# A change to a kernel

A Trainium2 kernel in raw Bass. Each change is traced through the code before it is run; then its result is given, and at the end why.

## The inputs

From the reference program:

~~~python
D_MODEL = 1024
BATCH = 1
SEQ = 512
DEPTH = 1
HEAD_DIM = 64
NSA_HEADS = 8
NSA_KV_GROUPS = 2
NSA_HPG = NSA_HEADS // NSA_KV_GROUPS
CMP_BLOCK = 32
CMP_STRIDE = 16
CMP_HIDDEN = 256
SEL_BLOCK = 64
SEL_TOPK = 16
NSA_WINDOW = 512
Q_BLOCK = 128
FORCE_SCORE = 1e6
DIL_GROUPS = ((128, 1), (512, 4), (2048, 16))
DIL_HPG = 4
DIL_HEADS = DIL_HPG * len(DIL_GROUPS)
DIL_BLOCK = 128
D_FF = -(-8 * D_MODEL // (3 * 256)) * 256
NSA_Q = NSA_HEADS * HEAD_DIM
NSA_KV = 3 * 2 * NSA_KV_GROUPS * HEAD_DIM
NSA_GATE = NSA_HEADS * 3
DIL_QKV = 3 * DIL_HEADS * HEAD_DIM
MERGE_GATE = 2 * D_MODEL
IN_SPLITS = tuple(int(c) for c in np.cumsum([NSA_Q, NSA_KV, NSA_GATE, DIL_QKV]))
D_IN = NSA_Q + NSA_KV + NSA_GATE + DIL_QKV + MERGE_GATE
NSA_OUT = NSA_HEADS * HEAD_DIM
DIL_OUT = DIL_HPG * HEAD_DIM
N_ALIBI = NSA_HEADS + DIL_HEADS
EPS = 1e-6
NEG_INF = -1e30
TINY = 1e-30
kernel_name = "hybrid_nsa_dilated_alibi_trunk"
_drawn_inputs = setup_inputs
def setup_inputs(seed: int = 0) -> dict:
    key = jax.random.key(seed)
    ks = jax.random.split(key, 16)
    def nrm(k, shape, fan):
        return jax.random.normal(k, shape, jnp.float32) * (fan ** -0.5)
    def gain(k, shape):
        return 1.0 + 0.01 * jax.random.normal(k, shape, jnp.float32)
    return {
        "x": jax.random.normal(ks[0], (BATCH, SEQ, D_MODEL), jnp.float32),
        "norm_mix": gain(ks[1], (DEPTH, D_MODEL)),
        "w_in": nrm(ks[2], (DEPTH, D_MODEL, D_IN), D_MODEL),
        "pe_k": 0.1 * jax.random.normal(ks[3], (DEPTH, CMP_BLOCK, HEAD_DIM), jnp.float32),
        "pe_v": 0.1 * jax.random.normal(ks[4], (DEPTH, CMP_BLOCK, HEAD_DIM), jnp.float32),
        "w_ck1": nrm(ks[5], (DEPTH, CMP_BLOCK * HEAD_DIM, CMP_HIDDEN), CMP_BLOCK * HEAD_DIM),
        "w_ck2": nrm(ks[6], (DEPTH, CMP_HIDDEN, HEAD_DIM), CMP_HIDDEN),
        "w_cv1": nrm(ks[7], (DEPTH, CMP_BLOCK * HEAD_DIM, CMP_HIDDEN), CMP_BLOCK * HEAD_DIM),
        "w_cv2": nrm(ks[8], (DEPTH, CMP_HIDDEN, HEAD_DIM), CMP_HIDDEN),
        "w_up_nsa": nrm(ks[9], (DEPTH, NSA_OUT, D_MODEL), NSA_OUT),
        "w_up_dil": nrm(ks[10], (DEPTH, DIL_OUT, D_MODEL), DIL_OUT),
        "w_out": nrm(ks[11], (DEPTH, D_MODEL, D_MODEL), D_MODEL),
        "norm_ffn": gain(ks[12], (DEPTH, D_MODEL)),
        "w_ffn_in": nrm(ks[13], (DEPTH, D_MODEL, 2 * D_FF), D_MODEL),
        "w_ffn_out": nrm(ks[14], (DEPTH, D_FF, D_MODEL), D_FF),
        "norm_final": gain(ks[15], (D_MODEL,)),
    }
def setup_inputs(seed=0):
    import zlib
    import numpy as np
    out = dict(_drawn_inputs(seed))
    spreads = {}
    factors = {'norm_mix': 8.0, 'pe_k': 8.0, 'pe_v': 10.514, 'norm_ffn': 33.077, 'norm_final': 32.717}
    for name, (base, spread) in spreads.items():
        noise = np.random.default_rng([zlib.crc32(name.encode()), seed]).standard_normal(out[name].shape)
        drawn = base * np.exp(spread * noise) if base else spread * noise
        out[name] = __import__('jax').numpy.asarray(drawn.astype(out[name].dtype))
    for name, factor in factors.items():
        out[name] = (out[name] * factor).astype(out[name].dtype)
    return out
~~~

## The kernel

This version passes the check below. Parts that the changes do not touch are left out, as marked.

~~~python
from contextlib import ExitStack
import concourse.bass as bass
from concourse import mybir
F32 = mybir.dt.float32
F32R = mybir.dt.float32r
I32 = mybir.dt.int32
ALU = mybir.AluOpType
ACT = mybir.ActivationFunctionType
AX = mybir.AxisListType
P = 128
D = 1024
S = 512
KC = D // P
TT = S // P
HD = 64
NH = 8
# ... lines 17 to 26 left out
QSCALE = HD ** -0.5
SLOPE = [2.0 ** (-8.0 * k / 20) for k in range(1, 21)]
SLOPE_DIL = [SLOPE[0:4], SLOPE[4:8], SLOPE[16:20]]
SLOPE_NSA = SLOPE[8:16]
# ... lines 31 to 33 left out
U_CMP, U_QB, U_KB, U_VB, U_QA, U_KA, U_VA, U_GM, U_UP, U_WO, U_IN, U_OUT = 0, 1, 4, 7, 10, 12, 13, 14, 22, 26, 30, 52
# ... lines 35 to 39 left out
Q_OFF = [0, 128, 384, 768]
# ... lines 41 to 52 left out
def schedule():
# ... lines 54 to 91 left out
    for n in range(2 * NH):
# ... lines 93 to 97 left out
        if n % 2 == 0 and n < 2 * NH - 2:
# ... lines 99 to 134 left out
def trunk(nc, x, norm_mix, w_in, pe_k, pe_v, w_ck1, w_ck2, w_cv1, w_cv2, w_up_nsa, w_up_dil,
          w_out, norm_ffn, w_ffn_in, w_ffn_out, norm_final, out, scratch):
    with ExitStack() as ctx:
        def sem(name):
            return ctx.enter_context(nc.semaphore(name))
        def at(name, shape, offset, dt=F32):
            return nc.alloc_sbuf_tensor_at(name, [P, *shape], dt, offset=offset)
        A = BASE
        E = A + 32768
# ... lines 144 to 147 left out
        G = Dd + 36864
        H = G + 4 * 4400
# ... lines 150 to 167 left out
        nbias = at("nsa_bias", [2, S], H + 14464)
# ... lines 169 to 173 left out
        sp = [at("probs0", [1280], E), at("probs1", [1280], E + 8192)]
        cbias = at("cmp_bias", [TT, NH, CMP], H + 4096)
# ... lines 176 to 178 left out
        dist = at("dist", [S], G + 512, I32)
        cmask = at("cmask", [S], G + 2560)
# ... lines 181 to 195 left out
        gate = at("gate", [TT, NH * 3], G + 15552)
        st = at("st", [4, 8], G + 15936)
        ust = at("ust", [2, 4, TT], G + 16064)
# ... lines 199 to 205 left out
        rrow = at("rrow", [S], H + 12288)
        rdiag = at("r_diag", [TT, P], H + 8192)
        ones = at("ones", [P], G + 17024)
        rhalf = at("rhalf", [2, TT], H + 14368)
        ctmp = at("cmp_tmp", [2, S], Fo)
        ya = at("ya", [4, S], H)
        yb = at("yb", [2, S], H + 8192)
        sc = at("cmp_p", [TT, NH, CMP], H)
        th = at("tanh_h", [4 * 2 * CMP], H + 4096)
        mhi, mlo = nhi, nlo
        x2 = at("x2", [TT, D], C)
        hhi, hlo = (at(f"h_{k}", [KC, S], Dd + o, F32R) for k, o in (("hi", 0), ("lo", 16384)))
        mt = at("merge_tmp", [2, 3, S], Fo - 2048)
        actt = at("act_t", [FT, S], A)
        ahi, alo = (at(f"a_{k}", [2, 2, S], A + 45056 + o, F32R) for k, o in (("hi", 0), ("lo", 8192)))
        tg = at("tanh_g", [2, S], A + 61440)
        tm = at("gate_mul", [2, S], A + 65536)
        gfin = at("gfin", [D], G + 512)
        sq = at("square", [D], H)
        gs = at("gate_scaled", [2, S], H + 4096)
        xg = at("xg", [TT, D], Dd)
        ps = [ctx.enter_context(nc.psum_tensor(f"bank{i}", [P, 512], F32)) for i in range(8)]
        x_in = [sem(f"x_in{i}") for i in range(TT)]
        rows_in, w2_in, gfin_in, x2_in = sem("rows_in"), sem("w2_in"), sem("gfin_in"), sem("x2_in")
        wck_in = [sem("wck_k_in"), sem("wck_v_in")]
        raw_full = [sem("raw_full0"), sem("raw_full1")]
        hi_done, lo_done, w_used = sem("hi_done"), sem("lo_done"), sem("w_used")
        pool_step, consts_ready = sem("pool_step"), sem("consts_ready")
        dve_step = sem("dve_step")
        rows_turned, cvec_ready = sem("rows_turned"), sem("cvec_ready")
        ss_ready, n_turned, n_hi, n_lo = (sem(k) for k in ("ss_ready", "n_turned", "n_hi", "n_lo"))
        first_raw, first_hi, first_lo = (sem(k) for k in ("first_raw", "first_hi", "first_lo"))
        r_ready, rdiag_ready, r_spread, rrow_ready, ones_ready = (
            sem(k) for k in ("r_ready", "rdiag_ready", "r_spread", "rrow_ready", "ones_ready"))
        cmp_tile_evac, rhalf_ready = sem("cmp_tile_evac"), sem("rhalf_ready")
        tile_ready, tile_evac_act, tile_evac_dve = (sem(k) for k in ("tile_ready", "tile_evac_act", "tile_evac_dve"))
        gm_tanh = sem("gm_tanh")
        cmp_tile_ready, blk_zeroed, blk_same, blk_cross, h_ready, h_tanh, hs_ready = (
            sem(k) for k in ("cmp_tile_ready", "blk_zeroed", "blk_same", "blk_cross", "h_ready",
                              "h_tanh", "hs_ready"))
        kv_ready, kv_evac = sem("kv_ready"), sem("kv_evac")
        v_rows_out = [sem("v_rows1_out"), sem("v_rows2_out")]
        v_rows_in = [sem("v_rows1_in"), sem("v_rows2_in")]
        ds_ready, ds_max, ds_exp, dstat_out, dstat_in, de_sub, de_exp, dw_ready, dw_out, dw_in = (
            sem(k) for k in ("ds_ready", "ds_max", "ds_exp", "dstat_out", "dstat_in", "de_sub", "de_exp",
                             "dw_ready", "dw_out", "dw_in"))
        dp_ready, dt_ready, dt_evac_act, dt_evac_dve, do_ready, do_evac = (
            sem(k) for k in ("dp_ready", "dt_ready", "dt_evac_act", "dt_evac_dve", "do_ready", "do_evac"))
# ... lines 254 to 259 stand in the diff
            sem(k) for k in ("s_ready", "s_max", "s_exp", "p_ready", "t_ready", "t_hi", "t_lo",
                             "o_ready", "y_half", "y_evac"))
        q_hi, q_lo, k_hi, k_lo, v_hi, v_lo = (sem(k) for k in ("q_hi", "q_lo", "k_hi", "k_lo", "v_hi", "v_lo"))
        y_hi, y_lo = sem("y_hi"), sem("y_lo")
        ab_ready, m_sum, m_hi, m_lo = (sem(k) for k in ("ab_ready", "m_sum", "m_hi", "m_lo"))
        wo_ready, x2_sum, x2_ss, h_turned, h_hi, h_lo = (
            sem(k) for k in ("wo_ready", "x2_sum", "x2_ss", "h_turned", "h_hi", "h_lo"))
        gu_ready, g_scaled, gu_tanh, gt_mul, gu_free = (
            sem(k) for k in ("gu_ready", "g_scaled", "gu_tanh", "gt_mul", "gu_free"))
        a_hi, a_lo, fo_ready, x3_sum, x3_ss, fin_ready, out_done = (
            sem(k) for k in ("a_hi", "a_lo", "fo_ready", "x3_sum", "x3_ss", "fin_ready", "out_done"))
        xg_ready, r3_ready, last_ready = (sem(k) for k in ("xg_ready", "r3_ready", "last_ready"))
        def slot_view(ring, u, k, n):
            return ring[u % 2][:, 0:k * n].rearrange("p (k n) -> p k n", k=k)
        def unit_used(u):
            if u == U_CMP:
                return cmp_tile_ready, 2
            if u < U_UP:
                return tile_ready, LAST_TILE[u] - 1
            if u < U_WO:
                return ab_ready, 2 * (u - U_UP) + 2
            if u < U_IN - 1:
                return w_used, u - U_WO + 1
            return wo_ready, 2 * TT
        def rows_of(g):
            return slice(HD * g, HD * g + HD)
        def v_columns(b, g):
            return va[:, :, 128 * b + HD * g:128 * b + HD * g + HD]
        v_rows = [nc.dram_tensor(f"v_rows{g}", (S, 256), F32, kind="Internal").ap() for g in (1, 2)]
        def blk_part(eng, a, g, s):
            rows = slice(HD * s, HD * s + HD)
            src = ctmp[HD * g:HD * g + HD, a, :].rearrange("p (s q c) -> p s q c", s=2, q=8)[:, s]
            code = cvec[rows, 16 + PP * a:32 + PP * a].rearrange("p (b q) -> p b q", q=8)
            for b in range(2):
                ins = eng.tensor_tensor(
                    blk[a][rows, 8 * b:8 * b + 8, g, 0:31], src[:, :, b:b + 31],
                    code[:, b, :].unsqueeze(2).to_broadcast([HD, 8, 31]), ALU.add)
            return ins
        block = ctx.enter_context(nc.Block())
        @block.sync
        def _(sp_):
            w_in_v = w_in[0].rearrange("(k p) n -> p k n", p=P)
            def load(u):
                if u >= 2:
                    sp_.wait_ge(lo_done, u - 1)
                full = raw_full[u % 2]
                if u < U_UP:
                    dst = slot_view(raw, u, KC, VA_N if u == U_VA else 256)
# ... lines 308 to 376 left out
            sp_.wait_ge(o_ready, 16)
# ... lines 378 to 404 left out
                    sp_.wait_ge(fin_ready, t + 1)
                else:
                    sp_.wait_ge(last_ready, 1)
                sp_.dma_start(out[0, P * t:P * t + P, :], xg[:, t, :]).then_inc(out_done, 16)
            sp_.wait_ge(out_done, 16 * TT)
        @block.gpsimd
        def _(pool):
            steps = [0]
            def link(ins):
                steps[0] += 1
                ins.then_inc(pool_step, 1)
                pool.wait_ge(pool_step, steps[0])
            link(pool.memset(ident[:], 0.0))
            pool.affine_select(out=ident[:], in_=ident[:], compare_op=ALU.not_equal, fill=1.0, base=0,
                               pattern=[[-1, P]], channel_multiplier=1).then_inc(consts_ready, 1)
            pool.iota(dist[:], [[-1, S]], base=384, channel_multiplier=1).then_inc(consts_ready, 1)
            link(pool.memset(cmask[:], 0.0))
            link(pool.affine_select(out=cmask[:], in_=cmask[:], compare_op=ALU.is_ge, fill=NEG, base=384,
                                    pattern=[[-1, S]], channel_multiplier=1))
            pool.affine_select(out=mask0[:], in_=cmask[:, 256:512], compare_op=ALU.is_ge, fill=NEG, base=0,
                               pattern=[[1, 256]], channel_multiplier=-1).then_inc(consts_ready, 1)
            pool.iota(distc[:], [[P, TT], [-16, CMP]], base=-31, channel_multiplier=1).then_inc(consts_ready, 1)
            link(pool.memset(maskc[:], 0.0))
            pool.affine_select(out=maskc[:], in_=maskc[:], compare_op=ALU.is_ge, fill=NEG, base=-31,
                               pattern=[[P, TT], [-16, CMP]], channel_multiplier=1).then_inc(consts_ready, 1)
            pool.memset(ones[:], 1.0).then_inc(ones_ready, 1)
            pool.wait_ge(n_turned, KC)
            pool.memset(blk[0][:], 0.0).then_inc(blk_zeroed, 1)
            pool.memset(blk[1][:], 0.0).then_inc(blk_zeroed, 1)
            pool.wait_ge(blk_zeroed, 2)
            for a in range(2):
                pool.wait_ge(cmp_tile_evac, a + 1)
                for g in range(2):
                    ins = blk_part(pool, a, g, g)
                ins.then_inc(blk_same, 1)
            def stack_vc(g):
                for r in range(4):
                    rows = slice(CMP * r, CMP * r + CMP)
                    ins = pool.tensor_copy(vcst[rows, r, HD:2 * HD], vc[rows, g, :])
                ins.then_inc(vc_hi, 1)
                pool.wait_ge(vc_hi, g + 1)
                for r in range(4):
                    rows = slice(CMP * r, CMP * r + CMP)
                    ins = pool.tensor_tensor(vcst[rows, r, 0:HD], vc[rows, g, :],
                                             vcst[rows, r, HD:2 * HD].bitcast(F32), ALU.subtract)
                ins.then_inc(vc_ready, 1)
            pool.wait_ge(cbias_ready, 1)
            pool.wait_ge(kv_evac, 2)
# ... lines 453 to 460 stand in the diff
                                   ALU.subtract).then_inc(m_lo, 1)
            pool.wait_ge(gfin_in, 16)
            pool.wait_ge(h_lo, 2 * TT)
            for t in range(3):
                pool.wait_ge(x3_sum, 2 * t + 2)
                pool.tensor_tensor(xg[:, t, :], x2[:, t, :], gfin[:], ALU.mult).then_inc(xg_ready, 1)
        @block.scalar
        def _(act):
            def split_hi(u):
                act.wait_ge(raw_full[u % 2], raw_count(u))
                if u >= 2:
                    act.wait_ge(*unit_used(u - 2))
                n = unit_parts(u)[1]
                act.copy(whi[u % 2][:, 0:n], raw[u % 2][:, 0:n]).then_inc(hi_done, 1)
            for row, src in ((0, norm_mix[0]), (8, norm_ffn[0])):
                act.dma_start(crows[row:row + 8, :], src.rearrange("(a b) -> a b", b=P)).then_inc(rows_in, 16)
            for row, src in ((16, pe_k), (32, pe_v)):
                act.dma_start(crows[row:row + PP, :],
                              src[0].rearrange("(a two) d -> a (two d)", two=2)).then_inc(rows_in, 16)
            act.wait_ge(first_raw, 16)
            act.copy(whi[0][:, 0:1024], raw[0][:, 0:1024]).then_inc(first_hi, 1)
            for t in range(TT):
                act.wait_ge(x_in[t], 16)
                if t >= 2:
                    act.wait_ge(ss_ready, t - 1)
                act.activation(xsq[:, t % 2, :], xs[:, t, :], ACT.Square,
                               accum_out=st[:, 0, t:t + 1]).then_inc(ss_ready, 1)
            act.wait_ge(cvec_ready, 1)
            def turned_hi(k):
                act.wait_ge(n_turned, k + 1)
                act.activation(nhi[:, k, :], ps[k % 4][:], ACT.Copy, scale=cvec[:, k:k + 1]).then_inc(n_hi, 1)
            for k in range(5):
                turned_hi(k)
            act.wait_ge(raw_full[0], 16)
            act.copy(whi[0][:, 1024:2048], raw[0][:, 1024:2048]).then_inc(hi_done, 1)
            for k in range(5, KC):
                turned_hi(k)
            def tile(n):
                u, a = TILES[n]
                if a == 0:
                    split_hi(u + 1)
                if u == U_CMP:
                    return
                b = ps[TILE_BANK[n]]
                if u >= U_GM:
                    act.wait_ge(tile_evac_dve, evac_count(n))
                    f = 2 * (u - U_GM) + a
                    act.activation(gm[:, f, :], gm[:, f, :], ACT.Tanh, scale=0.5).then_inc(gm_tanh, 1)
                elif by_act(n):
# ... lines 510 to 512 left out
                    if u == U_VA:
                        act.activation(gate[:, a, :], b[:, 256:VA_N], ACT.Tanh, scale=rhalf[:, 0, a:a + 1]).then_inc(gate_tanh, 1)
# ... lines 515 to 517 left out
                    act.activation(dst, b[:, 0:256], ACT.Copy, scale=st[:, 3, a:a + 1]).then_inc(tile_evac_act, 1)
            def cmp_hidden():
                act.wait_ge(h_ready, 1)
                act.activation(th[:], ps[2][:, 0:256], ACT.Tanh, scale=0.5).then_inc(h_tanh, 1)
            def exps(buf, cuts, bias, sums, done):
                for i, (a, b) in enumerate(cuts):
                    ins = act.activation(buf[:, a:b], buf[:, a:b], ACT.Exp, scale=-1.0, bias=bias[i], accum_out=sums[i])
                ins.then_inc(done, 1)
            def nsa_exps(n):
                act.wait_ge(s_max, n + 1)
                exps(sp[n % 2], [(Q_OFF[i], Q_OFF[i] + P * (i + 1)) for i in range(TT)],
                     [ust[:, n % 2, 0, i:i + 1] for i in range(TT)],
                     [ust[:, n % 2, 1, i:i + 1] for i in range(TT)], s_exp)
# ... lines 531 to 541 left out
            for job, n in SCHEDULE:
# ... lines 543 to 582 left out
                elif job == "split_v":
                    if n >= 2:
                        act.wait_ge(o_ready, 5 + n)
# ... lines 586 to 590 left out
                elif job == "turn":
                    if n:
                        act.wait_ge(o_ready, n)
# ... lines 594 to 602 left out
                elif job == "out" and n % 2:
                    act.wait_ge(o_ready, n + 1)
# ... lines 605 to 616 left out
            for t in range(TT):
                for half in range(2):
                    act.wait_ge(h_turned, 2 * t + half + 1)
                    for k in range(4 * half, 4 * half + 4):
                        ins = act.activation(hhi[:, k, P * t:P * t + P], ps[2 * t + half][:, P * (k % 4):P * (k % 4) + P],
                                             ACT.Copy, scale=cvec[:, 8 + k:9 + k])
# ... lines 623 to 633 left out
            def tanh_gate(i, s):
                act.wait_ge(g_scaled, i * 2 + (s + 1))
                act.wait_ge(gt_mul, i * 2 + (s + 1))
                act.activation(tg[:, s, :], gs[:, s, :], ACT.Tanh, scale=0.5).then_inc(gu_tanh, 1)
# ... lines 638 to 659 left out
            def final_scale(t):
                act.wait_ge(xg_ready, t + 1)
                act.wait_ge(r3_ready, t // 2 + 1)
                act.activation(xg[:, t, :], xg[:, t, :], ACT.Copy, scale=st[:, 3, t:t + 1]).then_inc(fin_ready, 1)
# ... lines 664 to 671 left out
        def _(dve):
            steps = [0]
            def link(ins):
                steps[0] += 1
                ins.then_inc(dve_step, 1)
                dve.wait_ge(dve_step, steps[0])
# ... lines 678 to 682 left out
            def rsqrt(ss, v, y, t1, done=None):
                link(dve.tensor_scalar(v, ss, 1.0 / D, EPS, ALU.mult, ALU.add))
                link(dve.tensor_scalar(t1.bitcast(I32), v.bitcast(I32), 1, None, ALU.logical_shift_right))
                link(dve.tensor_scalar(y.bitcast(I32), t1.bitcast(I32), -1.0, float(0x5F3759DF), ALU.mult, ALU.add))
                for step in range(3):
                    link(dve.tensor_tensor(t1, y, y, ALU.mult))
                    link(dve.scalar_tensor_tensor(out=t1, in0=t1, scalar=-0.5, in1=v, op0=ALU.mult, op1=ALU.mult))
                    last = dve.scalar_tensor_tensor(out=y, in0=t1, scalar=1.5, in1=y, op0=ALU.add, op1=ALU.mult)
# ... lines 691 to 693 left out
                    else:
                        link(last)
            def r_diagonal(norm):
                ins = dve.tensor_tensor(rdiag[:], ident[:].unsqueeze(1).to_broadcast([P, TT, P]),
                                        st[:, 3, 0:4].unsqueeze(2).to_broadcast([P, TT, P]), ALU.mult)
                ins.then_inc(rdiag_ready, 1)
            def spread_r(norm, bank):
                dve.wait_ge(r_spread, norm + 1)
                dve.tensor_copy(rrow[:], ps[bank][:]).then_inc(rrow_ready, 1)
                dve.wait_ge(rrow_ready, norm + 1)
            dve.wait_ge(rows_turned, 1)
            dve.tensor_copy(cvec[:], ps[4][:, 0:48]).then_inc(cvec_ready, 1)
            dve.wait_ge(cvec_ready, 1)
            dve.wait_ge(first_hi, 1)
            dve.tensor_tensor(wlo[0][:, 0:1024], raw[0][:, 0:1024], whi[0][:, 0:1024].bitcast(F32),
                              ALU.subtract).then_inc(first_lo, 1)
            for k in range(KC):
                dve.wait_ge(n_hi, k + 1)
                dve.scalar_tensor_tensor(out=nlo[:, k, :], in0=ps[k % 4][:], scalar=cvec[:, k:k + 1],
                                         in1=nhi[:, k, :].bitcast(F32), op0=ALU.mult, op1=ALU.subtract).then_inc(n_lo, 1)
                if k == 4:
                    dve.wait_ge(hi_done, 1)
                    dve.tensor_tensor(wlo[0][:, 1024:2048], raw[0][:, 1024:2048], whi[0][:, 1024:2048].bitcast(F32),
                                      ALU.subtract).then_inc(lo_done, 1)
            dve.wait_ge(ss_ready, TT)
            rsqrt(st[:, 0, 0:4], st[:, 0, 4:8], st[:, 3, 0:4], st[:, 3, 4:8], (r_ready, 1))
            dve.wait_ge(consts_ready, 1)
            r_diagonal(0)
            dve.tensor_scalar(rhalf[:, 0, :], st[:, 3, 0:4], 0.5, None, ALU.mult).then_inc(rhalf_ready, 1)
            def turned_lo(lo, hi, bank, gain, t, half, done):
                for k in range(4 * half, 4 * half + 4):
                    ins = dve.scalar_tensor_tensor(
                        out=lo[:, k, P * t:P * t + P], in0=bank[:, P * (k % 4):P * (k % 4) + P],
                        scalar=gain[:, k:k + 1], in1=hi[:, k, P * t:P * t + P].bitcast(F32),
                        op0=ALU.mult, op1=ALU.subtract)
                ins.then_inc(done, 1)
            def dil_bias():
                dve.wait_ge(consts_ready, 5)
                m2i = mask2[:].bitcast(I32)
                link(dve.tensor_scalar(m2i, dist[:, 384:512], 3, None, ALU.bitwise_and))
                link(dve.tensor_scalar(mask2[:], m2i, 0.0, NEG, ALU.is_gt, ALU.mult))
                link(dve.tensor_tensor(mask2[:], mask2[:], cmask[:, 384:512], ALU.add))
                for h in range(4):
                    for g, (a, b, mask) in enumerate(((0, 256, mask0[:]), (256, 384, cmask[:, 384:512]), (384, 512, mask2[:]))):
                        ins = dve.scalar_tensor_tensor(
                            out=dbias[:, h, a:b], in0=dist[:, 512 - (b - a):512],
                            scalar=-SLOPE_DIL[g][h] * min(DIL[g], 4), in1=mask, op0=ALU.mult, op1=ALU.add)
                link(ins)
            def cmp_bias():
                for h in range(NH):
# ... lines 744 to 752 stand in the diff
                    split_lo(u + 1)
                if u == U_CMP:
                    if a == 0:
                        spread_r(0, 0)
                    dve.wait_ge(cmp_tile_ready, a + 1)
                    dst = ctmp[:, a, :].rearrange("p (s q c) -> p c q s", s=2, q=8)
                    src, row = (v.rearrange("p (c q s) -> p c q s", q=8, s=2) for v in (ps[4 + a][:], rrow[:]))
                    dve.tensor_tensor(dst, src, row, ALU.mult).then_inc(cmp_tile_evac, 1)
                elif u == U_VA:
                    dve.wait_ge(gate_tanh, a + 1)
                    dve.tensor_scalar(gate[:, a, :], gate[:, a, :], 0.5, 0.5, ALU.mult, ALU.add).then_inc(gate_ready, 1)
                elif not by_act(n):
                    dve.wait_ge(tile_ready, n - 1)
                    src, row = ps[TILE_BANK[n]][:], rrow[:]
                    if u < U_VB:
                        g = (u - U_QB) % 3
                        dst = (qb if u < U_KB else kb)[:, 2 * g + a, :]
                        if g:
                            dst = dst.rearrange("p (r t) -> p r t", r=4)
                            src, row = (v.rearrange("p (t r) -> p r t", r=4) for v in (src, row))
                    elif u < U_KA:
                        dst = qa[:, 2 * (u - U_QA) + a, :]
                    elif u == U_KA:
                        if a == 0:
                            dve.wait_ge(v_rows_in[0], 16)
                        dst = ka[:, a, :]
                    else:
                        dst = gm[:, 2 * (u - U_GM) + a, :]
                    scale = QSCALE if u < U_KB or U_QA <= u < U_KA else 1.0
                    dve.scalar_tensor_tensor(out=dst, in0=src, scalar=scale, in1=row,
                                             op0=ALU.mult, op1=ALU.mult).then_inc(tile_evac_dve, 1)
                    if u == U_QB:
                        if a == 0:
                            dve.wait_ge(blk_zeroed, 2)
                            dve.wait_ge(cmp_tile_evac, 2)
                        for g in range(2):
                            ins = blk_part(dve, a, g, 1 - g)
                        ins.then_inc(blk_cross, 1)
            def cmp_hidden():
                dve.wait_ge(h_tanh, 1)
                dve.scalar_tensor_tensor(out=hs[:].rearrange("p a b -> p (a b)"), in0=th[:], scalar=1.0,
                                         in1=ps[2][:, 0:256], op0=ALU.add, op1=ALU.mult).then_inc(hs_ready, 1)
                dil_bias()
            def cmp_kv():
                link(dve.memset(kc[:], 0.0))
                dve.wait_ge(kv_ready, 1)
                for g in range(2):
                    rows, cols = slice(HD * g, HD * g + HD), slice(CMP * g, CMP * g + CMP)
                    ins = dve.tensor_scalar(kc[rows, cols], ps[3][rows, cols], 0.5, None, ALU.mult)
                ins.then_inc(kv_evac, 1)
# ... lines 803 to 810 stand in the diff
                h = 2 * (n // 6) + hh
                dve.wait_ge(ds_ready, n + 1)
                if n >= 6:
                    dve.wait_ge(dt_ready, 2 * (n - 6) + 2)
                for i in range(TT):
                    a, b = dil_cuts(g)[i]
                    bank, c = B_PLACE[i] if g == 0 else (0, P * i)
                    base = (0, 256, 384)[g]
                    end = base + (256 if g == 0 else P)
                    ins = dve.tensor_tensor_reduce(
                        dp[:, hh, a:b], ps[bank][:, c:c + b - a], dbias[:, h, end - (b - a):end], -1.0, -NEG,
                        ALU.add, ALU.min, dm[:, g, i, hh:hh + 1])
                ins.then_inc(ds_max, 1)
            def dil_merge(half):
                dve.wait_ge(ds_exp, 6 * half + 6)
                dve.wait_ge(dstat_in, 32 * half + 32)
                stat = [dm[:, 0, :, :], tok[:, :, 0, :], tok[:, :, 1, :]]
                link(dve.tensor_tensor(dmx[:, 0], stat[0][:, :, 0:2], stat[1][:, :, 0:2], ALU.min))
                link(dve.tensor_tensor(dmx[:, 1], stat[2][:, :, 0:2], dmx[:, 0], ALU.min))
                for g in range(NG):
                    ins = dve.tensor_tensor(de[:, g], dmx[:, 1], stat[g][:, :, 0:2], ALU.subtract)
                ins.then_inc(de_sub, 1)
                dve.wait_ge(de_exp, half + 1)
                for g in range(NG):
                    link(dve.tensor_tensor(dz[:, g], stat[g][:, :, 2:4], de[:, g], ALU.mult))
                link(dve.tensor_tensor(dmx[:, 0], dz[:, 0], dz[:, 1], ALU.add))
                link(dve.tensor_tensor(dmx[:, 1], dz[:, 2], dmx[:, 0], ALU.add))
                link(dve.reciprocal(dmx[:, 2], dmx[:, 1]))
                if half:
                    dve.wait_ge(dw_out, 32)
                for g in range(NG):
                    ins = dve.tensor_tensor(dw[:, g], de[:, g], dmx[:, 2], ALU.mult)
                ins.then_inc(dw_ready, 1)
                dil_scale(6 * half)
                dil_scale(6 * half + 1)
            def dil_scale(n):
                m = n % 6
                g, hh = m // 2, m % 2
                if m == 0:
                    dve.wait_ge(dw_ready, n // 6 + 1)
                if m == 2:
                    dve.wait_ge(dw_in, 32 * (n // 6) + 32)
                for i, (a, b) in enumerate(dil_cuts(g)):
                    w = dw[:, 0, i, hh:hh + 1] if g == 0 else dwl[:, g - 1, i, hh:hh + 1]
                    ins = dve.tensor_scalar(dp[:, hh, a:b], dp[:, hh, a:b], w, None, ALU.mult)
                ins.then_inc(dp_ready, 1)
            def dil_turn(n):
                if 1 <= n % 6 < 5:
# ... lines 859 to 864 left out
            def dil_out(n):
# ... lines 866 to 873 left out
                else:
                    dve.wait_ge(do_evac, n - 1)
                    yv = y.rearrange("p (t r) -> p r t", r=4)
                    dve.tensor_tensor(yv, o.rearrange("p (r t) -> p r t", r=4), yv, ALU.add).then_inc(do_evac, 1)
            def cmp_scores():
                dve.wait_ge(cs_ready, 1)
                dve.wait_ge(cbias_ready, 1)
                for i in range(TT):
                    dst, bias = (v[:, i].rearrange("p (g j) n -> p j g n", g=2) for v in (sc, cbias))
                    src = ps[i // 2][:, 256 * (i % 2):256 * (i % 2) + 256].rearrange("p (j g n) -> p j g n", j=4, g=2)
                    ins = dve.tensor_tensor(dst, src, bias, ALU.add)
                ins.then_inc(cs_added, 1)
                dve.wait_ge(cs_added, 1)
                s3 = sc[:].rearrange("p i h n -> p (i h) n")
                link(dve.tensor_reduce(cst[:, 0], s3, AX.X, ALU.max))
                link(dve.tensor_scalar(cst[:, 0], cst[:, 0], NEG / 10, None, ALU.max))
                dve.tensor_tensor(s3, s3, cst[:, 0].unsqueeze(2).to_broadcast([P, 32, CMP]),
                                  ALU.subtract).then_inc(cs_sub, 1)
            def cmp_scale():
                s3 = sc[:].rearrange("p i h n -> p (i h) n")
                dve.wait_ge(cs_exp, 1)
                link(dve.tensor_reduce(cst[:, 1], s3, AX.X, ALU.add))
                link(dve.tensor_scalar(cst[:, 1], cst[:, 1], TINY, None, ALU.max))
                link(dve.reciprocal(cst[:, 0], cst[:, 1]))
                dve.wait_ge(gate_ready, TT)
                c0 = cst[:, 0].rearrange("p (i h) -> p i h", i=TT)
                g0 = gate[:].rearrange("p i (h b) -> p i h b", b=3)
                link(dve.tensor_tensor(cst[:, 1].rearrange("p (i h) -> p i h", i=TT), c0, g0[:, :, :, 0], ALU.mult))
                dve.tensor_tensor(s3, s3, cst[:, 1].unsqueeze(2).to_broadcast([P, 32, CMP]),
                                  ALU.mult).then_inc(cp_ready, 1)
            def cmp_turn():
                for g in range(2):
                    dve.wait_ge(pc_hi_ready, g + 1)
                    dve.tensor_tensor(pclo[g][:], ps[g][:], pchi[g][:].bitcast(F32), ALU.subtract).then_inc(pc_lo_ready, 1)
            def split_q(h):
                rows, others = rows_of(h // 4), rows_of(1 - h // 4)
                dve.wait_ge(q_hi, h + 1)
                dve.tensor_tensor(qst[h % 2][others, :], qa[rows, h % 4, :], qst[h % 2][rows, :].bitcast(F32),
                                  ALU.subtract).then_inc(q_lo, 1)
            def split_k(m):
                rows = rows_of(m // 2)
                dve.wait_ge(k_hi, m + 1)
                for half in range(2):
                    ins = dve.tensor_tensor(kst[rows_of(half), m % 2, 1, :], ka[rows, m % 2, :],
                                            kst[rows, m % 2, 0, :].bitcast(F32), ALU.subtract)
                ins.then_inc(k_lo, 1)
            def split_v(m):
                v = vst[m % 2]
                dve.wait_ge(v_hi, m + 1)
                dve.tensor_tensor(v[:, :, 0:HD], v_columns(m % 2, m // 2), v[:, :, HD:2 * HD].bitcast(F32),
                                  ALU.subtract).then_inc(v_lo, 1)
            def scores(n):
                dve.wait_ge(s_ready, n + 1)
                if n == 0:
# ... lines 928 to 933 stand in the diff
                    ins = dve.tensor_tensor_reduce(
# ... lines 935 to 949 stand in the diff
                    dve.tensor_tensor(ptlo[:, a:b], ps[3 + k][:, 0:b - a], pthi[:, a:b].bitcast(F32),
                                      ALU.subtract).then_inc(t_lo, 1)
            def head_out(h):
                dve.wait_ge(y_half, h + 1)
                dve.tensor_tensor(ya[rows_of(h // 4), h % 4, :], ps[6][0:HD, :], ytmp[0:HD, :], ALU.add).then_inc(y_evac, 1)
            def y_split_lo(part):
                for k in ((0, 1), (2,))[part]:
                    a, b, src = ((4, 6, yb[:]), (0, 3, ya[:, 0:3, :]), (3, 4, ya[:, 3:4, :]))[k]
                    dve.wait_ge(y_hi, k + 1)
                    dve.tensor_tensor(ylo[:, a:b, :], src, yhi[:, a:b, :].bitcast(F32), ALU.subtract).then_inc(y_lo, 1)
            for job, n in SCHEDULE:
                if job == "tile":
                    tile(n)
                elif job == "cmp_hidden":
                    cmp_hidden()
                elif job == "cmp_kv":
                    cmp_kv()
                elif job == "dil_scores":
                    dil_scores(n)
                elif job == "dil_merge":
                    dil_merge(n)
                elif job == "dil_turn":
                    dil_turn(n)
                elif job == "dil_out":
                    dil_out(n)
                elif job == "cmp_scale":
                    cmp_scale()
                elif job == "cmp_turn":
                    cmp_turn()
                elif job == "cmp_scores":
                    cmp_scores()
# ... lines 981 to 999 stand in the diff
                    split_k(n)
                elif job == "split_v":
                    split_v(n)
            for f in range(KC):
                if f % 2 == 0:
                    split_lo(U_UP + f // 2 + 1)
                dve.wait_ge(ab_ready, f + 1)
                if f == 0:
                    dve.wait_ge(gm_tanh, 2 * KC)
                if f >= 2:
                    dve.wait_ge(m_hi, f - 1)
                    dve.wait_ge(m_lo, f - 1)
                for k in range(2):
                    ins = dve.scalar_tensor_tensor(out=mt[:, f % 2, k, :], in0=gm[:, 8 * k + f, :], scalar=1.0,
                                                   in1=ps[2 * (f % 2) + k][:], op0=ALU.add, op1=ALU.mult)
                link(ins)
                dve.tensor_tensor(mt[:, f % 2, 2, :], mt[:, f % 2, 0, :], mt[:, f % 2, 1, :], ALU.add).then_inc(m_sum, 1)
            for u in range(U_WO + 1, U_IN + 1):
                split_lo(u)
            dve.sem_inc(gt_mul, 2)
            dve.sem_inc(gu_free, 2)
            dve.sem_inc(gu_tanh, 2)
            dve.wait_ge(x2_in, 16 * TT)
            def residual(t, factor, ready, done):
                for half in range(2):
                    dve.wait_ge(ready, 2 * t + half + 1)
                    q = x2[:, t, 512 * half:512 * half + 512]
                    dve.scalar_tensor_tensor(out=q, in0=ps[2 * t + half][:], scalar=factor, in1=q,
                                             op0=ALU.mult, op1=ALU.add).then_inc(done, 1)
            def h_low(t):
                for half in range(2):
                    dve.wait_ge(h_hi, 2 * t + half + 1)
                    turned_lo(hlo, hhi, ps[2 * t + half], cvec[:, 8:16], t, half, h_lo)
            for t in range(TT):
                residual(t, 0.5, wo_ready, x2_sum)
                if t:
                    h_low(t - 1)
            h_low(TT - 1)
            dve.wait_ge(x2_ss, TT)
            rsqrt(st[:, 1, 0:4], st[:, 1, 4:8], st[:, 3, 0:4], st[:, 3, 4:8], (r_ready, 2))
            r_diagonal(1)
            link(dve.tensor_scalar(rhalf[:, 1, :], st[:, 3, 0:4], 0.5, None, ALU.mult))
            def ffn_in_lo(i, s):
                o = 1 - s
                dve.wait_ge(hi_done, i * 2 + (U_IN + 2 + s))
                dve.tensor_tensor(wlo[o][:, 0:2048], raw[o][:, 0:2048], whi[o][:, 0:2048].bitcast(F32),
                                  ALU.subtract).then_inc(lo_done, 1)
            def ffn_in_act(i, s):
                dve.wait_ge(gu_ready, i * 2 + (s + 2))
                dve.wait_ge(gu_tanh, i * 2 + (s + 1))
                dve.tensor_tensor(gs[:, s, :], ps[2 * s][:], rrow[:], ALU.mult).then_inc(g_scaled, 1)
                dve.wait_ge(gu_tanh, i * 2 + (s + 3))
                dve.wait_ge(gu_free, i * 2 + (s + 1))
                dve.scalar_tensor_tensor(out=tm[:, s, :], in0=tg[:, s, :], scalar=1.0, in1=gs[:, s, :],
                                         op0=ALU.add, op1=ALU.mult).then_inc(gt_mul, 1)
                dve.wait_ge(gt_mul, i * 2 + (s + 3))
                dve.tensor_tensor(actt[:, i * 2 + s, :], ps[2 * s + 1][:], tm[:, s, :],
                                  ALU.mult).then_inc(gu_free, 1)
# ... lines 1058 to 1085 left out
            for pair in range(2):
                for t in (2 * pair, 2 * pair + 1):
                    residual(t, rhalf[:, 1, t:t + 1], fo_ready, x3_sum)
                if pair:
                    dve.wait_ge(x3_sum, 2 * TT)
                    link(dve.tensor_tensor(xg[:, t, :], x2[:, t, :], gfin[:], ALU.mult))
# ... lines 1092 to 1095 left out
            dve.tensor_scalar(xg[:, 3, :], xg[:, 3, :], st[:, 3, 3:4], None, ALU.mult).then_inc(last_ready, 1)
        @block.tensor
        def _(pe):
# ... lines 1099 to 1246 left out
            def scores(n):
# ... lines 1248 to 1250 left out
                else:
                    pe.wait_ge(s_max, n)
# ... lines 1253 to 1261 left out
            def turn(n):
                pe.wait_ge(p_ready, n + 1)
# ... lines 1264 to 1267 left out
                for js in ((0,), (1, 3), (2,)):
                    for j in js:
                        bank, c = K_PLACE[j]
                        for i in range(j, TT):
                            a = Q_OFF[i] + P * j
                            ins = pe.transpose(ps[bank][:, c + P * (i - j):c + P * (i - j) + P],
                                               sp[n % 2][:, a:a + P], ident[:])
                    ins.then_inc(t_ready, 1)
            def out_(n):
# ... lines 1277 to 1279 left out
                if b == 0:
# ... lines 1281 to 1284 left out
                    pe.wait_ge(vc_ready, g + 1)
# ... lines 1286 to 1293 left out
                ins.then_inc(o_ready, 1)
# ... lines 1295 to 1444 left out
~~~

## The check

Each version is built for the chip and then run in the instruction-level simulator with its race detector on. The run must end, and the outputs must be finite and agree with the reference within bounds. A version can fail by a data race, a semaphore race, a deadlock, NaN or inf, wrong values, a read of memory that it has not written, or a refusal by the build. The simulator fills memory that was never written with NaN and refuses most reads of bytes that still belong to an earlier tile. The race detector takes semaphore waits and drains, with what follows from them, as order. Queue order serves between TensorE's matmuls and transposes, except in the row-tile case below; on another engine it does not order a compute instruction's write after an earlier compute instruction's read, whatever the distance. It also counts as data races, when nothing orders them, two engines on one PSUM bank and 32-partition quadrant, reads included; two matmuls from different row tiles of one tiling mode into one bank and quadrant; and two Pool instructions in which different Q7 cores both read or both write the same 16 partitions, the cores being counted from each operand's start partition. A wait on an engine's compute instruction covers its earlier compute instructions. Most reads of SBUF or PSUM bytes last written under another tensor's name are refused, padding included.

## Change 1, to the kernel above

~~~diff
--- before.py
+++ after.py
@@ -254,6 +254,7 @@
         cs_ready, cs_added, cs_sub, cs_exp, cp_ready, ct_ready, pc_hi_ready, pc_lo_ready = (
             sem(k) for k in ("cs_ready", "cs_added", "cs_sub", "cs_exp", "cp_ready", "ct_ready",
                              "pc_hi_ready", "pc_lo_ready"))
+        pw_ready, nbias_part, nbias_ready = (sem(k) for k in ("pw_ready", "nbias_part", "nbias_ready"))
         cbias_ready, vc_zeroed, vc_hi, vc_ready = (sem(k) for k in ("cbias_ready", "vc_zeroed", "vc_hi", "vc_ready"))
         gate_tanh, gate_ready = sem("gate_tanh"), sem("gate_ready")
         s_ready, s_max, s_exp, p_ready, t_ready, t_hi, t_lo, o_ready, y_half, y_evac = (
@@ -453,8 +454,27 @@
             pool.memset(vcst[:].bitcast(F32), 0.0).then_inc(vc_zeroed, 1)
             pool.wait_ge(vc_zeroed, 1)
             stack_vc(0)
-            pool.wait_ge(o_ready, 7)
-            stack_vc(1)
+            def nsa_bias(h):
+                if h >= 2:
+                    pool.wait_ge(s_max, 2 * h - 2)
+                pool.tensor_scalar(nbias[:, h % 2, :], dist[:], -SLOPE_NSA[h], 1.0, ALU.mult, ALU.mult).then_inc(nbias_part, 1)
+                pool.wait_ge(nbias_part, h + 1)
+                pool.tensor_tensor(nbias[:, h % 2, :], nbias[:, h % 2, :], cmask[:], ALU.add).then_inc(nbias_ready, 1)
+            def scale(n):
+                pool.wait_ge(pw_ready, n + 1)
+                for i in range(TT):
+                    q = sp[n % 2][:, Q_OFF[i]:Q_OFF[i] + P * (i + 1)]
+                    ins = pool.tensor_scalar(q, q, ust[:, n % 2, 3, i:i + 1], 1.0, ALU.mult, ALU.mult)
+                ins.then_inc(p_ready, 1)
+            nsa_bias(0)
+            nsa_bias(1)
+            for n in range(2 * NH):
+                scale(n)
+                if n == 8:
+                    pool.wait_ge(o_ready, 7)
+                    stack_vc(1)
+                if n % 2 and n < 2 * NH - 4:
+                    nsa_bias(n // 2 + 2)
             for f in range(KC):
                 pool.wait_ge(m_hi, f + 1)
                 pool.tensor_tensor(mlo[:, f, :], mt[:, f % 2, 2, :], mhi[:, f, :].bitcast(F32),
@@ -744,9 +764,6 @@
                     ins = dve.scalar_tensor_tensor(out=cbias[:, :, h, :], in0=distc[:], scalar=-SLOPE_NSA[h],
                                                    in1=maskc[:], op0=ALU.mult, op1=ALU.add)
                 ins.then_inc(cbias_ready, 1)
-            def nsa_bias(h):
-                link(dve.scalar_tensor_tensor(out=nbias[:, h % 2, :], in0=dist[:], scalar=-SLOPE_NSA[h],
-                                              in1=cmask[:], op0=ALU.mult, op1=ALU.add))
             def tile(n):
                 u, a = TILES[n]
                 if a == 0:
@@ -803,8 +820,6 @@
                 dve.wait_ge(kv_ready, 2)
                 dve.tensor_scalar(vc[:], ps[2][:, 128:256].rearrange("p (g d) -> p g d", g=2), 0.5, None, ALU.mult).then_inc(kv_evac, 1)
                 cmp_bias()
-                nsa_bias(0)
-                nsa_bias(1)
             def dil_scores(n):
                 m = n % 6
                 g, hh = m // 2, m % 2
@@ -928,6 +943,8 @@
                     dve.wait_ge(dt_ready, 24)
                 if n >= 2:
                     dve.wait_ge(t_ready, 3 * (n - 1))
+                if n % 2 == 0:
+                    dve.wait_ge(nbias_ready, n // 2 + 1)
                 for i in range(TT):
                     bank, c = S_PLACE[i]
                     w = P * (i + 1)
@@ -935,15 +952,14 @@
                         sp[n % 2][:, Q_OFF[i]:Q_OFF[i] + w], ps[bank][:, c:c + w], nbias[:, n // 2 % 2, 384 - P * i:512],
                         -1.0, -NEG, ALU.add, ALU.min, ust[:, n % 2, 0, i:i + 1])
                 ins.then_inc(s_max, 1)
-            def scale(n):
+            def pass_weights(n):
                 h, b = n // 2, n % 2
                 dve.wait_ge(s_exp, n + 1)
+                if n >= 2:
+                    dve.wait_ge(p_ready, n - 1)
                 link(dve.reciprocal(ust[:, n % 2, 2, :], ust[:, n % 2, 1, :]))
-                link(dve.tensor_tensor(ust[:, n % 2, 3, :], ust[:, n % 2, 2, :], gate[:, :, 3 * h + 1 + b], ALU.mult))
-                for i in range(TT):
-                    q = sp[n % 2][:, Q_OFF[i]:Q_OFF[i] + P * (i + 1)]
-                    ins = dve.tensor_scalar(q, q, ust[:, n % 2, 3, i:i + 1], None, ALU.mult)
-                ins.then_inc(p_ready, 1)
+                dve.tensor_tensor(ust[:, n % 2, 3, :], ust[:, n % 2, 2, :], gate[:, :, 3 * h + 1 + b],
+                                  ALU.mult).then_inc(pw_ready, 1)
             def turn(n):
                 for k, (a, b) in enumerate(T_CUTS):
                     dve.wait_ge(t_hi, 3 * n + k + 1)
@@ -981,19 +997,17 @@
                 elif job == "scores":
                     scores(n)
                     if n == 0:
-                        scale(0)
+                        pass_weights(0)
                 elif job == "turn":
                     turn(n)
                     if n < 15:
-                        scale(n + 1)
+                        pass_weights(n + 1)
                     else:
                         y_split_lo(0)
                 elif job == "out" and n % 2:
                     head_out(n // 2)
                     if n == 15:
                         y_split_lo(1)
-                    elif n < 12:
-                        nsa_bias(n // 2 + 2)
                 elif job == "split_q":
                     split_q(n)
                 elif job == "split_k":
~~~

### Trace

1. The diff, hunk by hunk.
- Hunk 1: new semaphores `pw_ready`, `nbias_part`, `nbias_ready`.
- Hunk 2: Pool gains `nsa_bias(h)` (writes `nbias[:, h % 2, :]` from `dist`, `cmask`) and `scale(n)` (in place on `sp[n % 2]`, scalar `ust[:, n % 2, 3, i]`, increments `p_ready`). `stack_vc(1)` and its `o_ready` wait move behind `scale(8)`.
- Hunks 3 and 4: the DVE `nsa_bias` and its calls in `cmp_kv` go.
- Hunk 5: DVE `scores(n)` waits `nbias_ready >= n // 2 + 1` for even n.
- Hunk 6: DVE `scale` becomes `pass_weights`, which writes `ust[:, n % 2, 2:4, :]`, waits `p_ready >= n - 1` and increments `pw_ready`.
- Hunk 7: calls renamed, the `nsa_bias` call in the "out" job goes.

2. Operand legality. `nbias`, `dist`, `cmask`, `sp` and `ust` come from `at(...)`, so all are in SBUF. The Trainium skill, "PSUM — Partial Sum Buffer", bars GpSimd from PSUM, and no new Pool instruction names `ps`. Every new Pool operand spans 128 partitions from partition 0, so each Q7 core keeps its own 16. `dist` is int32 with values 384 + p - j, from -127 to 511, exact in fp32. Whether the builder takes an int32 input to a Pool `tensor_scalar` with float output: the Trainium skill does not say.

3. Values. The old form computed `dist * (-slope) + cmask`. The new form computes `dist * (-slope) * 1.0` and then adds `cmask`. `scale` multiplies by the weight and then by 1.0. The arithmetic is unchanged.

4. First Pool writes, `nsa_bias(0)` and `nsa_bias(1)`. `nbias` lies at `H + 14464` with 2 x 512 x 4 = 4096 bytes per partition. Among the printed tensors, `rrow` ends at H + 12288 + 2048 = H + 14336, and `rhalf` ends at H + 14368 + 32 = H + 14400. Neither reaches `nbias`. The remaining allocations are left out. Pool has passed `pool.wait_ge(cbias_ready, 1)`, incremented by `cmp_bias()`, the DVE call just ahead of the old `nsa_bias(0)`. All DVE work that preceded the old write therefore precedes the new one. `dist` and `cmask` are Pool's own writes, covered by the later `link` waits on `pool_step` and by `pool.wait_ge(vc_hi, g + 1)`. The read-after-write inside `nsa_bias` is closed by `pool.wait_ge(nbias_part, h + 1)`.

5. Refill of `nbias`. The condition `n % 2 and n < 12` gives n = 1, 3, ..., 11 and h = 2, ..., 7. With h = 0 and 1 that is eight increments, and DVE waits up to 14 // 2 + 1 = 8. Does `nsa_bias(2)` overwrite slot 0 too early? Its readers are `scores(0)` and `scores(1)`, and the wait is `s_max >= 2`. For h = 7, slot 1 was read by `scores(10)` and `scores(11)`, and the wait is `s_max >= 12`. That closes the DVE reads. The earlier Pool add on the same slot, from `nsa_bias(h - 2)`, was waited on by `scores(2h - 4)` through `nbias_ready`, which precedes that `s_max` count. Odd `scores(n)` follows the even wait on the same queue.

6. `ust` field 3. `pass_weights(n)` writes it and increments `pw_ready`, and Pool `scale(n)` waits `pw_ready >= n + 1`. Is the rewrite at n ordered after Pool's read at n - 2? `p_ready >= n - 1` means `scale(0..n-2)` are done: for n = 2 the wait is 1, for n = 15 it is 14. Field 2 is rewritten by the reciprocal at n after the DVE read in `pass_weights(n - 2)`. That read carried `pw_ready`, Pool waited on it, and `p_ready` returns it to DVE. The `link` on the multiply is gone. Its only consumer is now Pool, which the semaphore covers. `gate` is read as before, after `gate_ready` in `cmp_scale`.

7. `ust` field 1. ACT writes it as `accum_out` in `nsa_exps(n)` after `s_max >= n + 1`. The earlier reader is the linked reciprocal of `pass_weights(n - 2)`. For n >= 2, `scores(n)` waits `t_ready >= 3 * (n - 1)`, which is PE `turn(n - 2)`. That turn waited `p_ready >= n - 1`, which follows `pw_ready >= n - 1`. The chain orders the read before the ACT write.

8. `sp[n % 2]`. The writers in order are DVE scores, ACT exp, Pool scale, then PE reads. ACT to Pool runs `s_exp >= n + 1`, then `pw_ready`, then Pool's wait. Pool to PE is `pe.wait_ge(p_ready, n + 1)`, and the four slices 0:128, 128:384, 384:768 and 768:1280 are disjoint, with the increment on the last one. The check states that a wait on an engine's compute instruction covers its earlier compute instructions. The next DVE write, `scores(n + 2)`, follows `t_ready >= 3 * (n + 1)`. `p_ready` has one incrementing engine and 16 increments, as before.

9. Deadlock through `nbias_ready`? `scores(4)` needs `nsa_bias(2)`, which Pool runs after `scale(1)`. That needs `pass_weights(1)`, issued in the DVE "turn" job 0. Generally `scores(2h)` needs the "turn" job 2h - 4 ahead of it on DVE. In the passing code `scores(2h)` waited for PE `turn(2h - 2)`, which needed the DVE scale of 2h - 2, issued in "turn" job 2h - 3. So that job already precedes `scores(2h)` in the schedule, and `s_max >= 2h - 2` comes from earlier scores. No cycle forms here.

10. Deadlock through `stack_vc(1)`. Pool runs `scale(8)`, waits `o_ready >= 7`, runs `stack_vc(1)`, then `scale(9)`. `o_ready >= 7` needs PE `out_(0..6)`, and these need `vc_ready >= 1` only. They need turns up to 6, with scales up to 6 done. A cycle needs either `out_(6)` behind PE `turn(9)`, or `out_(8)` (g = 1, waiting `vc_ready >= 2`) ahead of something that `scale(8)` needs. ACT's "turn" job waits `o_ready >= n`, so ACT `turn(7)` needs `out_(6)`. DVE `turn(7)` waits on `t_hi` and then issues `pass_weights(8)`. So `o_ready >= 7` already holds when `scale(8)` ends, provided ACT's turn job is the incrementer of `t_hi`; those lines are left out. `out_(8)` consumes the transposes of `turn(8)`, which needs `scale(8)`, and in turn `scores(8)`, all ahead of it on PE. `stack_vc(1)` then needs nothing further from PE. The `vcst` overwrite keeps its old guard, and `out_(6)` is the last even pass of group 0.

11. Tail. Pool ends with `scale(15)`, issued after DVE `turn(14)`, then waits on `m_hi`. The last Pool writes of `nbias` and `sp` are consumed under `nbias_ready` and `p_ready` before the DVE and PE reads that ended those regions' use. The removed `link` calls in the DVE `nsa_bias` also ordered earlier DVE reads before later DVE writes. The remaining `link` on each reciprocal still does so once per n, and `cs_added` and the links of `cmp_scores` follow `cmp_kv` if the schedule keeps that order, which is left out.

12. Weighing. No fault follows from the printed lines. The riskiest new accesses are the Pool refill of `nbias`, closed by `pool.wait_ge(s_max, 2 * h - 2)`, and the rewrite of `ust` field 3, closed by `dve.wait_ge(p_ready, n - 1)`. The remaining risks are an unseen occupant of the `nbias` bytes, a removed `link` that covered an unseen DVE write, and a refusal of the Pool operand forms. The forecast is a pass.

Verdict before the run: it passes the check (chance of passing: 77 in 100).

### Result

The version failed with a data race.

~~~text
RaceCondition: Serialization hazard (Pool instruction with Q7 core 0 reading SBUF partitions 32-47 then Pool instruction with Q7 core 2 reading SBUF partitions 32-47): the earlier instruction is Pool instruction #32 and engine Pool is only synchronized with Pool instructions through #30 when the current instruction issues; two Q7 cores both reading, or both writing, the same 16 SBUF partitions at the same time can corrupt data and hang the Pool engine (seen on trn2 hardware). Make the Pool engine wait for the earlier instruction's completion before it issues the current one.
Earlier instruction:
I-435 :  PL TensorTensor out=[dt.float32r@vc_stack_103_set+16512:[[512, 32], [1, 64]]] in=[dt.float32@vc_102_set+4096:[[128, 32], [1, 64]], dt.float32@vc_stack_103_set+16576:[[512, 32], [1, 64]]] op=AluOpType.subtract 
Current instruction:
I-438 :  PL TensorScalarPtr out=[dt.float32@nsa_bias_74_set:[[1024, 128], [1, 512]]] in=[dt.int32@dist_90_set:[[512, 128], [1, 512]], -0.08246924442330589, 1] op0=AluOpType.mult reverse0=False op1=AluOpType.mult reverse1=False apply_transpose=False is_tensor_scalar_addr=False is_scalar_tensor_tensor=False is_tensor_tensor_scan=False negate_second_output=False  update:S[nbias_part]++1
~~~

## Trying a fix

Instruction #32 (I-435) is the r = 1 subtract of `stack_vc(0)`: offset 16512 is 32 * 512 + 128, so it starts at partition 32 and core 0 reads 32-47. I-438 is the first `tensor_scalar` of `nsa_bias(0)`, whose 128 partitions give 32-47 to core 2. Pool's last wait, on `vc_hi`, covers the copies through #30, not the subtracts, and the change put full-height work directly behind them. Pool must wait for `vc_ready` at the end of `stack_vc`; placed there, the wait serves `nsa_bias(0)` and `scale(9)` alike. The same slip stands in the other direction at n = 8: `scale(8)` reads and writes 128 partitions, then the copies of `stack_vc(1)` start at 32, 64 and 96. `o_ready >= 7` does not cover `scale(8)`; `p_ready >= 9` does.

~~~diff
--- before.py
+++ after.py
@@ -450,4 +450,5 @@
                                              vcst[rows, r, HD:2 * HD].bitcast(F32), ALU.subtract)
                 ins.then_inc(vc_ready, 1)
+                pool.wait_ge(vc_ready, g + 1)
             pool.wait_ge(cbias_ready, 1)
             pool.wait_ge(kv_evac, 2)
@@ -473,4 +474,5 @@
                 if n == 8:
                     pool.wait_ge(o_ready, 7)
+                    pool.wait_ge(p_ready, 9)
                     stack_vc(1)
                 if n % 2 and n < 2 * NH - 4:
~~~

Each passage between 32-row and 128-row Pool work now waits for its last instruction, which covers the earlier ones. `vc_ready` reaches g + 1 and `p_ready` reaches 9 by instructions Pool has already issued, so neither wait can deadlock, and later increments follow the waits. The residual risk is a second fault that the first one hid, likely in left-out tensors over the `nbias` bytes or in the schedule around `o_ready >= 7`. A pass is the likelier end. Chance of passing: 84 in 100.

The patched version passed the check.

The run confirms that the two added waits leave no race that the check sees; the patched version was not run on a chip. No run tested the `vc_ready` wait or the `p_ready` wait alone, so the hazard between `scale(8)` and `stack_vc(1)` is not proven. That `o_ready >= 7` leaves `scale(8)` uncovered rests partly on the left-out schedule. The patch cures the fault, keeps the whole change, and gives up the overlap of neighbouring Pool instructions there.

## Why change 1 failed

The check's description decides the case: two unordered Pool instructions race if different Q7 cores both read the same 16 partitions, the cores being counted from each operand's start partition.

Before the change `pool.wait_ge(o_ready, 7)` stood behind `stack_vc(0)`. It follows PE's `pe.wait_ge(vc_ready, g + 1)`, and so the subtracts.

The message names no tensor that both instructions use. It says that such a pair can corrupt data and hang the Pool engine, as seen on trn2 hardware.

The trace in hindsight. Step 2 stopped short: "Every new Pool operand spans 128 partitions from partition 0, so each Q7 core keeps its own 16." That holds among the new instructions, but the step left out their neighbours on the queue. One is printed: `stack_vc` slices `rows = slice(CMP * r, CMP * r + CMP)`, which starts above partition 0 for r = 1 to 3.

Step 4 cited `pool.wait_ge(vc_hi, g + 1)` for `dist` and `cmask` and did not ask what it leaves open behind it. Step 1 noted that the `o_ready` wait moves, and no step asked what it had ordered after `stack_vc(0)`. Step 10 examined `stack_vc(1)` for deadlock and overwrite, not for its new neighbours. Step 12's "No fault follows from the printed lines" is false.

To carry over. When new work is placed on the Pool queue, or a Pool wait is moved, compare the start partitions of each instruction with those of its unwaited Pool neighbours, even on unrelated tensors. Where different start partitions make different Q7 cores both read, or both write, the same 16 partitions, as with a slice starting at 32 beside a 128-partition operand, look for a Pool wait that follows the earlier instruction's completion.
